# A change to a kernel

A Trainium2 kernel in raw Bass. Each change is traced through the code before it is run; then its result is given, and at the end why.

## The inputs

From the reference program:

~~~python
D_MODEL = 1024
BATCH = 1
SEQ = 512
DEPTH = 2
N_EVEN = (DEPTH + 1) // 2
N_ODD = DEPTH // 2
D_FF = 2816
RMS_EPS = 1e-6
ROPE_THETA = 10000.0
GLA_HEADS = 4
GLA_DK = 64
GLA_DV = 128
GLA_GATE_RANK = 16
GLA_GATE_TAU = 16.0
GLA_CHUNK = 64
POOL_WINDOWS = (2, 4, 8, 16)
POOL_GROUPS = 4
POOL_GROUP_DIM = 128
POOL_DIM = POOL_GROUPS * POOL_GROUP_DIM
ATT_HEADS = 8
ATT_KV_HEADS = 2
ATT_HEAD_DIM = 128
IDX_HEADS = 4
IDX_DIM = 64
TOPK_MAX = 256
Q_BLOCK = 128
EVEN_SIZES = (GLA_HEADS * GLA_DK, GLA_HEADS * GLA_DK, GLA_HEADS * GLA_DV, GLA_HEADS * GLA_DV, GLA_GATE_RANK, POOL_DIM)
EVEN_IN = sum(EVEN_SIZES)
EVEN_SPLITS = tuple(int(s) for s in np.cumsum(EVEN_SIZES)[:-1])
EVEN_MIX = GLA_HEADS * GLA_DV + POOL_DIM
ODD_SIZES = (ATT_HEADS * ATT_HEAD_DIM, ATT_KV_HEADS * ATT_HEAD_DIM, ATT_KV_HEADS * ATT_HEAD_DIM, IDX_HEADS * IDX_DIM, IDX_DIM, IDX_HEADS)
ODD_IN = sum(ODD_SIZES)
ODD_SPLITS = tuple(int(s) for s in np.cumsum(ODD_SIZES)[:-1])
CHUNK = 64
def setup_inputs(seed=0):
    out = dict(first_inputs(seed))
    for name, value in second_inputs(seed + 1).items():
        if name != "x":
            out[name + "_2"] = value
    return out
def setup_inputs(seed=0):
    import zlib
    import numpy as np
    out = dict(_drawn_inputs(seed))
    spreads = {}
    factors = {'ffn1_norm': 3.213,
     'ffn2_norm': 4.175,
     'gla_out_norm': 14.901,
     'pool_scale': 10.645,
     'final_norm': 2.782,
     'ada_b_2': 3.18,
     'a_norm_w_2': 3.113,
     'b_qn_w_2': 8.0,
     'b_kn_w_2': 8.0}
    for name, (base, spread) in spreads.items():
        noise = np.random.default_rng([zlib.crc32(name.encode()), seed]).standard_normal(out[name].shape)
        drawn = base * np.exp(spread * noise) if base else spread * noise
        out[name] = __import__('jax').numpy.asarray(drawn.astype(out[name].dtype))
    for name, factor in factors.items():
        out[name] = (out[name] * factor).astype(out[name].dtype)
    return out
~~~

## The kernel

This version passes the check below. Parts that the changes do not touch are left out, as marked.

~~~python
from contextlib import ExitStack
import concourse.bass as bass
from concourse import mybir
ALU = mybir.AluOpType
ACT = mybir.ActivationFunctionType
AX = mybir.AxisListType
F32 = mybir.dt.float32
F32R = mybir.dt.float32r
I32 = mybir.dt.int32
P = 128
T = 512
D = 1024
# ... lines 13 to 67 left out
    def __init__(self, sem, names, lead=0):
        self.sem, self.names, self.n, self.lead = sem, list(names), len(names), lead
# ... lines 70 to 76 left out
    def after(self, name, turn=0):
# ... lines 78 to 82 left out
def first_and_second_block(nc, a, out):
    with ExitStack() as ctx:
        def sem(name):
            return ctx.enter_context(nc.semaphore(name))
# ... lines 87 to 89 left out
            cursor[0] += -(-cols * 4 // 32) * 32
            return nc.alloc_sbuf_tensor_at(name, [parts, cols], dt, offset=at)
        hres = sb("hres", KT * T)
        x_hi, x_lo = sb("x_hi", KT * T, F32R), sb("x_lo", KT * T, F32R)
        w_raw = [sb(f"w_raw{s}", D) for s in range(RAW)]
        w_hi = [sb(f"w_hi{s}", D, F32R) for s in range(SPLIT)]
        w_lo = [sb(f"w_lo{s}", D, F32R) for s in range(SPLIT)]
        sumsq, rstd = sb("sumsq", T), sb("rstd", T)
        arena = cursor[0]
        cursor[0] += 48 * T * 4
        def tile(name, k, n=1, dt=F32):
            assert k + n <= 48
            return nc.alloc_sbuf_tensor_at(name, [P, n * T], dt, offset=arena + k * T * 4)
        h_hi, h_lo = tile("h_hi", 0, FT, F32R), tile("h_lo", FT, FT, F32R)
        gate_s = [tile(f"gate_s{s}", 44 + s) for s in range(2)]
        prod = [tile(f"prod{s}", 46 + s) for s in range(2)]
        xn = [tile(f"xn{s}", 4 + s) for s in range(2)]
        sq = [tile(f"sq{k}", 46 + k) for k in range(2)]
        diag = [tile(f"diag{k}", 44 + k) for k in range(2)]
        sq_w = [tile(f"sq_w{k}", 44 + k) for k in range(2)]
        sumsq_w = rstd
        ada_lo = sumsq
        ident_r, ones_r, causal_r = sb("ident_r", P, F32R), sb("ones_r", P, F32R), sb("causal_r", P, F32R)
        fox_pick = sb("fox_pick", FOX_HEADS)
        eye16, own_block = sb("eye16", INV_BLOCK), sb("own_block", INV_PART // INV_BLOCK)
        ident, ones, ones64 = sb("ident", P), sb("ones", P), sb("ones64", P)
        swap128, swap64 = sb("swap128", P), sb("swap64", P)
        not_above, in_block, off_block = sb("not_above", P), sb("in_block", P), sb("off_block", P)
        par = sb("par", 3 * P)
        ada_hi = nc.alloc_sbuf_tensor_at("ada_hi", [P, T], F32, offset=cursor[0])
        chunk_T = sb("chunk_T", P)
        gate_w = sb("gate_w", 256, parts=16)
        gla_cols = sb("gla_cols", 8 * GLA_CH)
        inv_count = sb("inv_count", 16 * POOL_GROUPS)
        ada_sum_at = cursor[0]
        ada_sum = [nc.alloc_sbuf_tensor_at(f"ada_sum{k}", [P, P], F32, offset=cursor[0] + k * P * 4) for k in range(4)]
        pool_w = sb("pool_w", POOL_GROUPS * P)
        small = sb("small", 80)
        eps_c, half_pi, nfox_b, dt_b, neg_a, eps2_c, eps_qk = (small[:, k:k + 1] for k in range(7))
        scale_qk = small[:, 7:8]
        std4, rs4 = (small[:, 56 + 8 * k:64 + 8 * k] for k in range(2))
        cond = sb("cond", KT)
        mod = sb("mod", ADA_P)
        gain2 = sb("gain2", 3 * KT)
        sw = sb("sw", KT)
        assert cursor[0] <= 229344, cursor[0]
        stage_rows = [tile(f"stage_rows{k}", 16 + k) for k in range(3)]
        x_part = tile("x_part", 4, KT)
        t_hi = [tile(f"t_hi{c}", FT + 14 + 2 * c, 2, F32R) for c in range(4)]
        t_lo = [tile(f"t_lo{c}", 14 + 2 * c, 2, F32R) for c in range(4)]
        w_both, w_all = tile("w_both", 13), tile("w_all", FT + 13)
        p7_copy = [sumsq[:, 0:HT], sumsq[:, HT:T]]
        x_in = tile("x_in", 0, 8)
        causal = tile("causal", 20)[:, 0:P]
        bank = [ctx.enter_context(nc.psum_tensor(f"bank{k}", [P, T], F32)) for k in range(8)]
        w_loaded = [sem(f"w_loaded{s}") for s in range(RAW)]
        part_loaded = sem("part_loaded")
        w_hi_done = sem("w_hi_done")
        w_lo_done = sem("w_lo_done")
        block_done = sem("block_done")
        tile_free = sem("tile_free")
        x_loaded, x_turned, x_taken = [sem(f"x_loaded{h}") for h in range(2)], sem("x_turned"), sem("x_taken")
        rows_loaded, params_loaded, rows_zeroed = sem("rows_loaded"), sem("params_loaded"), sem("rows_zeroed")
        rows_turned, rows_taken = sem("rows_turned"), sem("rows_taken")
        consts_made, gain_loaded = sem("consts_made"), sem("gain_loaded")
        eps_made, cond_made = sem("eps_made"), sem("cond_made")
        squared, sum_added = sem("squared"), sem("sum_added")
        squared_w, sum_added_w, sw_made, sw_squared = sem("squared_w"), sem("sum_added_w"), sem("sw_made"), sem("sw_squared")
        mean_done, std_done, rs_done = sem("mean_done"), sem("std_done"), sem("rs_done")
        diag_done, rstd_in_bank, rstd_done = sem("diag_done"), sem("rstd_in_bank"), sem("rstd_done")
        final_in_bank = sem("final_in_bank")
        weighted_done, shift_log, total_log = sem("weighted_done"), sem("shift_log"), sem("total_log")
        xn_done, x_hi_done, x_ready = sem("xn_done"), sem("x_hi_done"), sem("x_ready")
        silu_done, prod_done = sem("silu_done"), sem("prod_done")
        h_hi_done, h_ready = sem("h_hi_done"), sem("h_ready")
        ada_made, ada_added, ada_summed = sem("ada_made"), sem("ada_added"), sem("ada_summed")
        part_made, part_added, part_hi, part_lo = sem("part_made"), sem("part_added"), sem("part_hi"), sem("part_lo")
        left_hi, both_hi, row_hi, low_hi, all_hi = (sem(f"{n}_hi") for n in ("left", "both", "row", "low", "all"))
        left_lo, both_lo, row_lo, low_lo, all_lo = (sem(f"{n}_lo") for n in ("left", "both", "row", "low", "all"))
        both_added, three_added, low_added, all_added = (sem(f"{n}_added") for n in ("both", "three", "low", "all"))
# ... lines 170 to 175 stand in the diff
        out_normed, out_turned, out_stored = (sem(n) for n in ("out_normed", "out_turned", "out_stored"))
        out_taken = [sem(f"out_taken{h}") for h in range(2)]
        block = ctx.enter_context(nc.Block())
        pe_, act_, dve_, pool_, sp_ = nc.tensor, nc.scalar, nc.vector, nc.gpsimd, nc.sync
        def load_raw(sp, raw, src, i=0, n=0, cols=(0, P), kts=KT):
            sp.wait_ge(w_lo_done, raw + 1 + i * n)
            dst = w_raw[raw % RAW].rearrange("p (k c) -> p k c", c=P)[:, 0:kts, cols[0]:cols[1]]
            sp.dma_start(dst, src).then_inc(w_loaded[raw % RAW], 16)
        def load(sp, b, src, i=0, n=0, cols=(0, P), kts=KT):
            load_raw(sp, raw_of(b), src, i, n, cols, kts)
        def load_parts(sp, b, before, parts):
            raw = raw_of(b)
            sp.wait_ge(w_lo_done, raw + 1)
            for k, (src, (c0, c1)) in enumerate(parts):
                dst = w_raw[raw % RAW].rearrange("p (k c) -> p k c", c=P)[:, :, c0:c1]
                if k < len(parts) - 1:
                    sp.dma_start(dst, src).then_inc(part_loaded, 16)
                    sp.wait_ge(part_loaded, 16 * (before + k + 1))
                else:
                    sp.dma_start(dst, src).then_inc(w_loaded[raw % RAW], 16)
        def loaded(raw, i=0, n=0):
            return w_loaded[raw % RAW], 16 * (raw // RAW + 1) + i * (16 * n // RAW)
        def split_hi(act, b, i=0, n=0, raws=None):
            raw = raw_of(b)
            act.wait_ge(*loaded(raw, i, n if raws is None else raws))
            act.wait_ge(block_done, b + 1 + i * n)
            act.activation(w_hi[b % SPLIT][:], w_raw[raw % RAW][:], ACT.Copy).then_inc(w_hi_done, 1)
        def split_lo(dve, b, i=0, n=0):
            dve.wait_ge(w_hi_done, b + 1 + i * n)
            s = b % SPLIT
            dve.tensor_tensor(w_lo[s][:], w_raw[raw_of(b) % RAW][:], w_hi[s][:].bitcast(F32), ALU.subtract).then_inc(w_lo_done, 1)
        def products(pe, b, out, rhs_hi, rhs_lo, kts, first, last, i=0, n=0, part=None, parts=2, raws=None, low=None):
            if not part:
                pe.wait_ge(w_lo_done, RAW + raw_of(b) + 1 + i * (n if raws is None else raws))
            s = b % SPLIT
            for kk, kt in enumerate(kts):
                if part is not None and kk // (KT // parts) != part:
                    continue
                w = slice(kk * P, kk * P + P)
                for m, (lhs, rhs) in enumerate(((w_hi[s], rhs_hi), (w_hi[s], rhs_lo), (w_lo[s], rhs_hi))):
                    if low is not None and m == 1:
                        pe.wait_ge(x_ready, low)
                    mm = pe.matmul(out, lhs[:, w], rhs(kt), start=first and kk == 0 and m == 0,
                                   stop=last and kk == len(kts) - 1 and m == 2)
            if part is None or part == parts - 1:
                mm.then_inc(block_done, 1)
        def x_of(buf):
            return lambda kt: buf[:, kt * T:kt * T + T]
        def weight_cols(w, i, k0=0, k1=KT):
            return w.rearrange("(k p) n -> p k n", p=P)[:, k0:k1, i]
        def in_turns(eng, count, body):
            turns = count // 4
            if turns > 1:
                with eng.Fori(0, turns) as i:
                    for u in range(4):
                        body(u, i, 4)
            else:
                turns = 0
            for u in range(4 * turns, count):
                body(u, 0, 0)
        def project_sp(sp, w, b0, count, col0):
            in_turns(sp, count, lambda u, i, n: load(sp, b0 + u, weight_cols(w, bass.ds(col0 + u * P + i * (n * P), P)), i, n))
        def project_act(act, b0, count):
            in_turns(act, count, lambda u, i, n: split_hi(act, b0 + u + AHEAD, i, n))
        def project_pe(pe, run, b0, t0, count, r=None, begun=0):
            def one(u, i, n, part=None):
                if not part:
                    pe.wait_ge(tile_free, t0 + u + 1 + i * n)
                products(pe, b0 + u, bank[(t0 + u) % BANKS][:], x_of(x_hi), x_of(x_lo), range(KT), True, True, i, n, part)
            if not begun:
                first_product(pe, run, b0, t0)
                begun = 1
            if r in BY_TOKEN:
                mean_pe(pe, r)
            for u in range(begun, min(count, 4)):
                if u == begun and r is not None:
                    one(u, 0, 0, 0)
                    if r in BY_TOKEN:
                        spread_pe(pe, r)
                    else:
# ... lines 256 to 288 left out
        def down_act(act, b0, kts, after, begun=0):
# ... lines 290 to 306 left out
        def down_dve(dve, b0, t0, kts, scale, after=None, begun=0):
# ... lines 308 to 611 left out
        def ffn_act(act, f, r, after, gain=None):
# ... lines 613 to 636 left out
        def ffn_dve(dve, f, r, after, first=None):
# ... lines 638 to 674 left out
        def seven(f):
            return SEVEN.index(f) * SEVEN_N
# ... lines 677 to 688 left out
        LEFT_H, RIGHT_H = slice(0, T), slice(T, 2 * T)
        def seven_sp(sp, f, n, src):
            raw = raw_of(seven_block(f, n))
            c = seven(f) + n - 2
# ... lines 693 to 736 left out
            for k in range(4):
                w = slice(h * T + k * P, h * T + k * P + P)
                for m, (lhs, rhs) in enumerate(((hi, x_h), (hi, x_l), (lo, x_h))):
                    mm = pe.matmul(out, lhs[:, w], rhs[:, k, :], start=first and k == 0 and m == 0, stop=k == 3 and m == 2, skip_group_check=True)
            return mm
        def part_pair(m):
            return fourths(t_hi[m]), fourths(t_lo[m])
        def own_pair(k, t):
            return quarter(x_hi, k, t), quarter(x_lo, k, t)
        def first_and_seventh_pe(pe, f, n, which):
            c = seven(f) + n
            A, B = seven_banks(f, n)
            if which == 1:
                if n >= 2:
                    pe.wait_ge(first_taken, c - 1)
                    pe.wait_ge(last_joined, c - 1)
                else:
                    pe.wait_ge(tile_free, seven_tile(f, n) + 1)
                pe.wait_ge(left_lo, c + 1)
                seven_group(pe, slot_of(f, 1), 1, own_pair(0, T1), A[:, T1], True).then_inc(p1_done, 1)
            else:
                if n == 0:
                    pe.wait_ge(part_lo, 4 * SEVEN.index(f) + 4)
                pe.wait_ge(both_lo, c + 1)
                seven_group(pe, slot_of(f, 2), 0, part_pair(0), A[:, T2]).then_inc(p7_done, 1)
        def last_pe(pe, f, n):
            c = seven(f) + n
            pe.wait_ge(all_lo, c + 1)
            pe.wait_ge(last_joined, c + 1)
            pe.wait_ge(tile_free, BANKS + seven_tile(f, n) + 1)
            seven_group(pe, slot_of(f, 1), 0, own_pair(1, T2), seven_banks(f, n)[1][:, T1]).then_inc(p3_done, 1)
        def seven_pe(pe, f, one):
            one(7, part=0)
            first_and_seventh_pe(pe, f, 0, 7)
            one(7, part=1)
            for n in range(SEVEN_N):
                c = seven(f) + n
                A, B = seven_banks(f, n)
                pe.wait_ge(row_lo, c + 1)
                pe.wait_ge(p1_copied, c + 1)
                seven_group(pe, slot_of(f, 0), 0, part_pair(2), B[:, T1])
                pe.wait_ge(p7_copied, c + 1)
                seven_group(pe, slot_of(f, 0), 1, own_pair(1, T1), A[:, T1]).then_inc(p2_done, 1)
                if n:
                    last_pe(pe, f, n - 1)
                if n + 1 < SEVEN_N:
                    first_and_seventh_pe(pe, f, n + 1, 1)
                    first_and_seventh_pe(pe, f, n + 1, 7)
                pe.wait_ge(low_lo, c + 1)
                pe.wait_ge(p7_joined, c + 1)
                seven_group(pe, slot_of(f, 3), 0, part_pair(1), B[:, T1])
                seven_group(pe, slot_of(f, 3), 1, part_pair(3), B[:, T2]).then_inc(p4_done, 1)
            pe.sem_inc(block_done, 2 * SEVEN_N)
            o = 2 * (SEVEN_AT + SEVEN_N)
            one(o, part=0)
            last_pe(pe, f, SEVEN_N - 1)
            one(o, part=1)
        def left_act(act, f, n):
            b = seven_block(f, n)
            act.wait_ge(*loaded(raw_of(b)))
            if n:
                act.wait_ge(p1_done, seven(f) + n)
            else:
                act.wait_ge(block_done, b - 3 + SPLIT + 1)
            act.activation(w_hi[slot_of(f, 1)][:, RIGHT_H], w_raw[raw_of(b) % RAW][:, LEFT_H], ACT.Copy).then_inc(left_hi, 1)
        def both_act(act, f, n):
            c = seven(f) + n
            act.wait_ge(both_added, c + 1)
            if n:
                act.wait_ge(p7_done, c)
            else:
                act.wait_ge(block_done, seven_block(f, 0) - 2 + SPLIT + 1)
            act.activation(w_hi[slot_of(f, 2)][:, LEFT_H], w_both[:], ACT.Copy).then_inc(both_hi, 1)
        def row_act(act, f, n):
            c, b = seven(f) + n, seven_block(f, n)
            act.wait_ge(three_added, c + 1)
            if n:
                act.wait_ge(p2_done, c)
            else:
                act.wait_ge(block_done, b - 4 + SPLIT + 1)
# ... lines 817 to 823 stand in the diff
                act.wait_ge(block_done, b - 1 + SPLIT + 1)
            act.activation(w_hi[slot_of(f, 3)][:], w_raw[(raw_of(b) + 1) % RAW][:], ACT.Copy).then_inc(low_hi, 1)
        def all_act(act, f, n):
            c = seven(f) + n
            act.wait_ge(all_added, c + 1)
            if n:
                act.wait_ge(p3_done, c)
            act.activation(w_hi[slot_of(f, 1)][:, LEFT_H], w_all[:], ACT.Copy).then_inc(all_hi, 1)
        def copy_act(act, f, n):
            A, B = seven_banks(f, n)
            act.wait_ge(p7_done, seven(f) + n + 1)
            act.wait_ge(tile_free, seven_tile(f, n) + 2)
            act.activation(B[:, T1], A[:, T1], ACT.Copy).then_inc(p1_copied, 1)
            if n >= 2:
                act.wait_ge(last_joined, seven(f) + n - 1)
            act.activation(p7_copy[n % 2], A[:, T2], ACT.Copy).then_inc(p7_copied, 1)
        def seven_silu(act, f, n):
            s = (SEVEN_AT + n) % 2
            act.wait_ge(tile_free, BANKS + seven_tile(f, n) + 2)
            act.activation(gate_s[s][:], gate_s[s][:], ACT.Silu).then_inc(silu_done, 1)
        def seven_h_hi(act, f, n):
            act.wait_ge(prod_done, seven_pair(f, n))
            act.activation(h_hi[:, col(SEVEN_AT + n)], prod[(SEVEN_AT + n) % 2][:], ACT.Copy).then_inc(h_hi_done, 1)
        def next_hi(act, f, k):
            b = seven_block(f, SEVEN_N) + k
            c = seven(f) + SEVEN_N
            act.wait_ge(*loaded(raw_of(b)))
            act.wait_ge((p2_done, p3_done, p7_done, p4_done)[k], c)
            act.activation(w_hi[b % SPLIT][:], w_raw[raw_of(b) % RAW][:], ACT.Copy).then_inc(w_hi_done, 1)
        def seven_act(act, f):
            o0 = 2 * SEVEN_AT - 4
            pair = FT * f + SEVEN_AT - 1
            def silu(s):
                act.wait_ge(tile_free, BANKS + BASE[f"ffn{f}"][1] + o0 + 2 * s + 1)
                act.activation(gate_s[s][:], gate_s[s][:], ACT.Silu).then_inc(silu_done, 1)
            def high(s):
                act.wait_ge(prod_done, pair + s)
                act.activation(h_hi[:, col(SEVEN_AT - 2 + s)], prod[s][:], ACT.Copy).then_inc(h_hi_done, 1)
            silu(0)
            left_act(act, f, 0)
            high(0)
            both_act(act, f, 0)
            row_act(act, f, 0)
            silu(1)
            left_act(act, f, 1)
            copy_act(act, f, 0)
            both_act(act, f, 1)
            low_act(act, f, 0)
            high(1)
            for n in range(SEVEN_N):
                if n + 1 < SEVEN_N:
                    row_act(act, f, n + 1)
                else:
                    act.sem_inc(w_hi_done, 2 * SEVEN_N)
                    next_hi(act, f, 0)
                all_act(act, f, n)
                if n:
                    seven_silu(act, f, n - 1)
                if n + 2 < SEVEN_N:
                    left_act(act, f, n + 2)
                if n + 1 < SEVEN_N:
                    copy_act(act, f, n + 1)
                if n:
                    seven_h_hi(act, f, n - 1)
                if n + 1 < SEVEN_N:
                    low_act(act, f, n + 1)
                if n + 2 < SEVEN_N:
                    both_act(act, f, n + 2)
            next_hi(act, f, 1)
            seven_silu(act, f, SEVEN_N - 1)
            next_hi(act, f, 2)
            seven_h_hi(act, f, SEVEN_N - 1)
            next_hi(act, f, 3)
        def left_dve(dve, f, n):
            dve.wait_ge(left_hi, seven(f) + n + 1)
            k = slot_of(f, 1)
            dve.tensor_tensor(w_lo[k][:, RIGHT_H], w_raw[raw_of(seven_block(f, n)) % RAW][:, LEFT_H], w_hi[k][:, RIGHT_H].bitcast(F32),
                              ALU.subtract).then_inc(left_lo, 1)
        def both_dve(dve, f, n):
            dve.wait_ge(both_hi, seven(f) + n + 1)
            k = slot_of(f, 2)
            dve.tensor_tensor(w_lo[k][:, LEFT_H], w_both[:], w_hi[k][:, LEFT_H].bitcast(F32), ALU.subtract).then_inc(both_lo, 1)
        def row_dve(dve, f, n):
            dve.wait_ge(row_hi, seven(f) + n + 1)
            k = slot_of(f, 0)
            dve.tensor_tensor(w_lo[k][:], w_raw[raw_of(seven_block(f, n)) % RAW][:], w_hi[k][:].bitcast(F32), ALU.subtract).then_inc(row_lo, 1)
        def low_dve(dve, f, n):
            dve.wait_ge(low_hi, seven(f) + n + 1)
            k = slot_of(f, 3)
            dve.tensor_tensor(w_lo[k][:], w_raw[(raw_of(seven_block(f, n)) + 1) % RAW][:], w_hi[k][:].bitcast(F32), ALU.subtract).then_inc(low_lo, 1)
        def all_dve(dve, f, n):
            dve.wait_ge(all_hi, seven(f) + n + 1)
            k = slot_of(f, 1)
            dve.tensor_tensor(w_lo[k][:, LEFT_H], w_all[:], w_hi[k][:, LEFT_H].bitcast(F32), ALU.subtract).then_inc(all_lo, 1)
        def last_dve(dve, f, n):
            s = (SEVEN_AT + n) % 2
            A, B = seven_banks(f, n)
            dve.wait_ge(p4_done, seven(f) + n + 1)
            dve.tensor_tensor(prod[s][:, T2], B[:, T1], p7_copy[n % 2], ALU.add).then_inc(last_joined, 1)
            dve.scalar_tensor_tensor(prod[s][:, T1], B[:, T2], -1.0, rstd[:, T1], ALU.mult, ALU.mult).then_inc(tile_free, 1)
        def join_dve(dve, f, n):
            s = (SEVEN_AT + n) % 2
            A, B = seven_banks(f, n)
            dve.wait_ge(p2_done, seven(f) + n + 1)
            dve.wait_ge(p7_copied, seven(f) + n + 1)
            dve.tensor_tensor(B[:, T2], B[:, T1], p7_copy[n % 2], ALU.add).then_inc(p7_joined, 1)
            dve.tensor_tensor(gate_s[s][:, T1], A[:, T1], rstd[:, T1], ALU.mult).then_inc(first_taken, 1)
        def gate_dve(dve, f, n):
            s = (SEVEN_AT + n) % 2
            dve.wait_ge(p3_done, seven(f) + n + 1)
            dve.tensor_tensor(gate_s[s][:, T2], seven_banks(f, n)[1][:, T1], rstd[:, T2], ALU.mult).then_inc(tile_free, 1)
        def up_dve(dve, f, n):
            s = (SEVEN_AT + n) % 2
            dve.wait_ge(last_joined, seven(f) + n + 1)
            dve.scalar_tensor_tensor(prod[s][:, T2], prod[s][:, T2], -1.0, rstd[:, T2], ALU.mult, ALU.mult).then_inc(up_scaled, 1)
        def product_dve(dve, f, n):
            s = (SEVEN_AT + n) % 2
            dve.wait_ge(silu_done, seven_pair(f, n))
            dve.wait_ge(up_scaled, seven(f) + n + 1)
            dve.tensor_tensor(prod[s][:], prod[s][:], gate_s[s][:], ALU.mult).then_inc(prod_done, 1)
        def h_lo_dve(dve, f, n):
            h = col(SEVEN_AT + n)
            dve.wait_ge(h_hi_done, seven_pair(f, n))
            dve.tensor_tensor(h_lo[:, h], prod[(SEVEN_AT + n) % 2][:], h_hi[:, h].bitcast(F32), ALU.subtract).then_inc(h_ready, 1)
        def seven_dve(dve, f):
            b0, t0 = BASE[f"ffn{f}"]
            o0 = 2 * SEVEN_AT - 4
            pair = FT * f + SEVEN_AT - 1
            def gate(s):
                o = o0 + 2 * s
                dve.wait_ge(block_done, SPLIT + b0 + o + 1)
                dve.tensor_tensor(gate_s[s][:], bank[(t0 + o) % BANKS][:], rstd[:], ALU.mult).then_inc(tile_free, 1)
            def up(s):
                o = o0 + 2 * s + 1
                dve.wait_ge(block_done, SPLIT + b0 + o + 1)
                dve.tensor_tensor(prod[s][:], bank[(t0 + o) % BANKS][:], rstd[:], ALU.mult).then_inc(tile_free, 1)
            def product(s):
                dve.wait_ge(silu_done, pair + s)
                dve.wait_ge(tile_free, BANKS + t0 + o0 + 2 * s + 2)
                dve.tensor_tensor(prod[s][:], prod[s][:], gate_s[s][:], ALU.mult).then_inc(prod_done, 1)
            def low(s):
                h = col(SEVEN_AT - 2 + s)
                dve.wait_ge(h_hi_done, pair + s)
                dve.tensor_tensor(h_lo[:, h], prod[s][:], h_hi[:, h].bitcast(F32), ALU.subtract).then_inc(h_ready, 1)
            split_lo(dve, b0 + 2 * SEVEN_AT - 1)
            gate(0)
            left_dve(dve, f, 0)
            up(0)
            product(0)
            both_dve(dve, f, 0)
            low(0)
            row_dve(dve, f, 0)
            gate(1)
            left_dve(dve, f, 1)
            up(1)
            product(1)
            both_dve(dve, f, 1)
            for n in range(SEVEN_N):
                if n:
                    last_dve(dve, f, n - 1)
                low_dve(dve, f, n)
                if n == 0:
                    low(1)
                if n and n + 1 < SEVEN_N:
                    both_dve(dve, f, n + 1)
                join_dve(dve, f, n)
                if n + 1 < SEVEN_N:
                    row_dve(dve, f, n + 1)
                else:
                    dve.sem_inc(w_lo_done, 2 * SEVEN_N)
                    split_lo(dve, seven_block(f, SEVEN_N))
                if n:
                    gate_dve(dve, f, n - 1)
                all_dve(dve, f, n)
                if n:
                    up_dve(dve, f, n - 1)
                if n + 2 < SEVEN_N:
                    left_dve(dve, f, n + 2)
                if n:
                    product_dve(dve, f, n - 1)
                    h_lo_dve(dve, f, n - 1)
            n = SEVEN_N - 1
            last_dve(dve, f, n)
            gate_dve(dve, f, n)
            up_dve(dve, f, n)
            split_lo(dve, seven_block(f, SEVEN_N) + 1)
            product_dve(dve, f, n)
            split_lo(dve, seven_block(f, SEVEN_N) + 2)
            h_lo_dve(dve, f, n)
        def both_pool(pool, f, n):
            c, raw = seven(f) + n, raw_of(seven_block(f, n))
            pool.wait_ge(*loaded(raw))
            pool.wait_ge(*loaded(raw + 1))
            if n:
                pool.wait_ge(both_lo, c)
            pool.tensor_tensor(w_both[:], w_raw[raw % RAW][:, LEFT_H], w_raw[(raw + 1) % RAW][:, LEFT_H], ALU.add).then_inc(both_added, 1)
        def three_pool(pool, f, n):
            c, raw = seven(f) + n, raw_of(seven_block(f, n))
            pool.wait_ge(left_lo, c + 1)
            pool.wait_ge(both_added, c + 1)
            pool.tensor_tensor(w_raw[raw % RAW][:, LEFT_H], w_both[:], w_raw[(raw + 1) % RAW][:, RIGHT_H], ALU.add).then_inc(three_added, 1)
# ... lines 1025 to 1031 stand in the diff
            if n:
                pool.wait_ge(all_lo, c)
            w = w_raw[raw % RAW]
            pool.tensor_tensor(w_all[:], w[:, LEFT_H], w[:, RIGHT_H], ALU.add).then_inc(all_added, 1)
        def seven_pool(pool, f):
            parts_pool(pool, f)
            for n in range(2):
                both_pool(pool, f, n)
                three_pool(pool, f, n)
                low_pool(pool, f, n)
                if n == 0:
                    all_pool(pool, f, 0)
            for n in range(SEVEN_N - 1):
                all_pool(pool, f, n + 1)
                if n + 2 < SEVEN_N:
                    both_pool(pool, f, n + 2)
                    three_pool(pool, f, n + 2)
                    low_pool(pool, f, n + 2)
        def gla_windows(g):
            return [f"{n}{d}_{g}" for d in range(g + 1) for n in ("head", "sum")] + [f"cnt{g}", f"rest{g}", f"less{g}"]
        gla_qkvg = tile("gla_qkvg", 9, 12)
        gla_v_all = tile("gla_v_all", 41, TT)
        GLA_BLOCKS = ("a", "k0", "k1", "q0", "q1", "v0", "v1", "v2", "v3", "u3", "u2", "u1", "u0", "g0", "g1", "g2", "g3")
        GLA_COL = {"q": 0, "k": 256, "v": 512, "g": 1024, "a": 1536, "u": 1552}
        class Gla:
            b0, t0 = BASE["gla"]
            a_lr = tile("gla_a_lr", 8)
            q, k, v, g = ([gla_qkvg[:, n * T:n * T + T] for n in range(n0, n1)] for n0, n1 in ((0, 2), (2, 4), (4, 8), (8, 12)))
            u = [tile(f"gla_u{n}", (21, 30, 31, 32)[n]) for n in range(4)]
            zb, az, cum, rel = ([tile(f"gla_{n}{m}", 33 + 2 * k + m) for m in range(2)]
                                for k, n in enumerate(("zb", "az", "cum", "rel")))
            v_tok = [gla_v_all[:, k * T:k * T + T] for k in range(TT)]
            k_tok = [tile(f"gla_k_tok{m}", 45 + m) for m in range(2)]
            states = [tile(f"gla_states{m}", 33 + 2 * m, 2) for m in range(2)]
            probs = [tile(f"gla_probs{h}", h) for h in range(4)]
            o_sq, o_rs, o_n = [tile(f"gla_o_sq{h}", 39 + h) for h in range(2)], [tile(f"gla_o_rs{h}", (37, 38, 45, 46)[h]) for h in range(4)], v
            reset = tile("gla_reset", 47)
            win = [tile(f"gla_win{m}", 24 + m) for m in range(2)]
            e_mid, e_end, e_all, end = ([gla_cols[:, (2 * k + m) * GLA_CH:(2 * k + m + 1) * GLA_CH] for m in range(2)] for k in range(4))
            run_s, add_s = tile("gla_state", 22)[:, 0:P], tile("gla_add", 23)[:, 0:P]
            pe = Steps(sem("gla_pe"), ["z0", "z1", "vt0", "vt1", "kt0", "kt1", "vt2", "kv00", "kv01", "vt3", "sc0", "sc1", "sc2", "kv10", "kv11", "sc3",
                                       "o0", "o1", "sum0", "sum1", "o2", "pw3", "pw2", "o3", "sum2", "sum3", "pw1", "pw0"])
            act = Steps(sem("gla_act"), ["zb0", "az0", "zb1", "az1", "ez0", "ez1", "lz0", "lz1"]
                        + [f"{n}{m}" for m in range(2) for n in ("eq", "ek", "e_mid", "e_all", "e_end")]
                        + ["vt0", "vt1", "kt0", "kt1", "vt2", "vt3", "sq0", "sq1", "oc0", "oc1", "ln0", "ln1", "sq2", "sq3", "oc2", "oc3", "hi7", "hi6", "ln2", "ln3"]
                        + [f"rs{h}" for h in range(4)] + ["hi5", "hi4"] + [f"silu{h}" for h in range(4)] + ["hi0", "hi1", "hi2", "hi3"])
            dve = Steps(sem("gla_dve"), [f"{n}{m}" for m in range(2) for n in ("la", "cum", "rel", "end")]
                        + ["q0", "k0", "q1", "k1"]
                        + [f"{n}0{c}" for c in range(3) for n in ("add", "state", "scaled")] + ["pr0"]
                        + [f"{n}0{c}" for c in range(3, GLA_CH - 1) for n in ("add", "state", "scaled")] + ["pr1", "pr2"]
                        + [f"{n}1{c}" for c in range(4) for n in ("add", "state", "scaled")] + ["pr3"]
                        + [f"{n}1{c}" for c in range(4, GLA_CH - 1) for n in ("add", "state", "scaled")]
                        + ["pw3", "pw2", "lo7", "lo6", "pw1", "pw0"] + [f"on{h}" for h in range(4)] + ["lo5", "lo4"]
                        + [f"og{h}" for h in range(4)] + [f"lo{h}" for h in range(4)])
            pool = Steps(sem("gla_pool"), ["ones", "reset"] + [n for g in (3, 2, 1, 0) for n in gla_windows(g)])
            def out(h):
                return Gla.o_n[h] if h < 4 else Gla.u[h - 4]
        def gla_block(n):
            return Gla.b0 + GLA_BLOCKS.index(n)
        def gla_bank(n):
            return bank[(Gla.t0 + GLA_BLOCKS.index(n)) % BANKS]
        def gla_taken(n):
            return tile_free, BANKS + Gla.t0 + GLA_BLOCKS.index(n) + 1
        def gla_sp(sp):
            w, b0 = a["even_w_in"][0], Gla.b0
            for n in GLA_BLOCKS:
                if n == "a":
                    load(sp, b0, weight_cols(w, slice(GLA_COL["a"], GLA_COL["a"] + 16)), cols=(0, 16))
                else:
                    c = GLA_COL[n[0]] + int(n[1]) * P
                    load(sp, gla_block(n), weight_cols(w, slice(c, c + P)))
            down_sp(sp, a["even_w_out"][0], b0 + GLA_P, KT)
        def c3(x):
            return x[:, :].rearrange("p (c j) -> p c j", j=GLA_CHUNK)
        def gla_pe(pe, run, r):
            G, s = Gla, Gla.pe
            def project(n, part=None):
                if not part:
                    pe.wait_ge(tile_free, G.t0 + GLA_BLOCKS.index(n) + 1)
                products(pe, gla_block(n), gla_bank(n)[:], x_of(x_hi), x_of(x_lo), range(KT), True, True, part=part, parts=4)
# ... lines 1112 to 2914 left out
        def fox_dve(dve, after):
# ... lines 2916 to 2919 left out
            for n in range(16):
# ... lines 2921 to 2927 left out
                if n == 9:
# ... lines 2929 to 2934 left out
                    for q in (32, 96):
                        low = dve.scalar_tensor_tensor(F.c_parts[q:q + 32, :], F.cum[q:q + 32, :], -(FOX_DH ** 0.5), F.hi48[q:q + 32, :].bitcast(F32),
# ... lines 2937 to 3308 left out
~~~

## The check

Each version is built for the chip and then run in the instruction-level simulator with its race detector on. The run must end, and the outputs must be finite and agree with the reference within bounds. A version can fail by a data race, a semaphore race, a deadlock, NaN or inf, wrong values, a read of memory that it has not written, or a refusal by the build. The simulator fills memory that was never written with NaN and refuses most reads of bytes that still belong to an earlier tile.

## Change 1, to the kernel above

~~~diff
--- before.py
+++ after.py
@@ -170,6 +170,7 @@
         p1_done, p7_done, p2_done, p3_done, p4_done = (sem(f"p{n}_done") for n in (1, 7, 2, 3, 4))
         p1_copied, p7_copied, p7_joined, first_taken, last_joined, up_scaled = (
             sem(n) for n in ("p1_copied", "p7_copied", "p7_joined", "first_taken", "last_joined", "up_scaled"))
+        low_sum = [sem(f"low_sum{k}") for k in range(2)]
         normed = sem("normed")
         mod_done = sem("mod_done")
         gain_done = sem("gain_done")
@@ -817,7 +818,7 @@
             act.activation(w_hi[slot_of(f, 0)][:], w_raw[raw_of(b) % RAW][:], ACT.Copy).then_inc(row_hi, 1)
         def low_act(act, f, n):
             c, b = seven(f) + n, seven_block(f, n)
-            act.wait_ge(low_added, c + 1)
+            act.wait_ge(low_sum[n % 2], 16 * (c // 2 + 1))
             if n:
                 act.wait_ge(p4_done, c)
             else:
@@ -1025,7 +1026,8 @@
         def low_pool(pool, f, n):
             raw = raw_of(seven_block(f, n)) + 1
             w = w_raw[raw % RAW]
-            pool.tensor_tensor(w[:, LEFT_H], w[:, LEFT_H], w[:, RIGHT_H], ALU.add).then_inc(low_added, 1)
+            pool.wait_ge(both_added, seven(f) + n + 1)
+            pool.dma_start(w[:, LEFT_H], w[:, RIGHT_H], accum_op=ALU.add).then_inc(low_sum[n % 2], 16)
         def all_pool(pool, f, n):
             c, raw = seven(f) + n, raw_of(seven_block(f, n))
             pool.wait_ge(three_added, c + 1)
~~~

### Trace

1. The diff, in order.
 - Hunk 1 adds two semaphores, `low_sum[0]` and `low_sum[1]`.
 - Hunk 2 changes the wait in `low_act` from `low_added >= c + 1` to `low_sum[n % 2] >= 16 * (c // 2 + 1)`.
 - Hunk 3 turns the Pool add over `w_raw[(raw + 1) % RAW]` into a GpSimd-issued accumulating DMA. Its source is columns 512:1024 and its destination columns 0:512. A wait on `both_added` comes first, and completion adds 16.

2. Is the operand form legal? Both sides are SBUF, fp32, 128 partitions by 512 contiguous elements, with no cast and disjoint halves. The Trainium skill's DMA section ties accumulate-during-DMA to the software path, which is GpSimd, the engine used here. The sum LEFT + RIGHT is the same value as before. No destination element is named twice.

3. Does the descriptor scratch still have room? The skill's SBUF page reserves 16 KiB per partition for it, while the assert allows 229344 of 229376 bytes. The start of `cursor` is left out.
 - `16 * n // RAW` must be 16 per turn of four, so RAW = 4; four slots give SPLIT = 4.
 - Large buffers: 16384 + 32768 + 16384 + 32768 + 4096 + 98304 = 200704.
 - The constants come to roughly 12 KiB, some of their sizes being unseen, so about 213000 in all.
 - Adding 16384 gives about 229300, near the asserted bound. That fits a cursor starting above a reserved scratch, but the exact total cannot be formed. Nothing printed shows an overlap.

4. Do the bytes exist before the DMA touches them? `both_pool` waits `loaded(raw)` and `loaded(raw + 1)` and then increments `both_added`. The DMA waits `both_added >= seven(f) + n + 1`. Trip f index 0, n = 0 waits 1, n = 1 waits 2, and a middle n = 4 waits 5. Only Pool increments it, once per trip. The load is therefore complete, and `both_pool`'s read of LEFT has finished before LEFT is overwritten.

5. Does `three_pool` collide with the DMA? It reads RIGHT of slot raw+1, which the DMA also only reads. It writes LEFT of slot raw, a different buffer. `all_pool` reads slot raw, judged by its use of `three_added` and the row sum; its `w` is `w_raw[raw % RAW]`. No overlap appears.

6. Formerly `low_added` followed `three_pool` on Pool. Can Act now run ahead of `three_pool`, letting slot raw+1 be reloaded under its read? `row_act(0)` stands before `low_act(0)`, and `row_act(n + 1)` before `low_act(n + 1)`. `row_act` waits `three_added >= c + 1`. So every `low_hi` and `low_lo` still implies that `three_pool(n)` completed.

7. Do the counts fit across a second `f`? This needs `seven(f)` even, so SEVEN_N must be even.
 - `row_act` at n = 0 waits for block b-4, so slot 0 is b mod 4.
 - `next_hi` with k = 0 writes slot (b + 2*SEVEN_N) mod 4 and waits `p2_done`, the release of `slot_of(f, 0)`.
 - These agree only if 2*SEVEN_N is a multiple of 4, so SEVEN_N is even.
 - Then c and n share parity. c = 0 waits 16 on sem 0, c = 1 waits 16 on sem 1, c = 2 waits 32 on sem 0. The last trip, and the next f's first with c = SEVEN_N, each count exactly their own DMA.

8. Can two DMAs on one semaphore be in flight, so that partial increments mix? `low_pool(n + 2)` follows `all_pool(n + 1)`, which waits `all_lo >= seven(f) + n + 1`. That comes from `all_dve(n)` after `all_act(n)`, and Act passed `low_act(n)` earlier. The full 16 for n had thus arrived and its wait had passed. The other parity has its own semaphore.

9. Readers after the DMA: `low_act` reads all of slot raw+1 after the full count, and `low_dve` follows through `low_hi`. The reload waits in `seven_sp` are left out. If they rest on `low_lo`, the DMA is included. Any unseen wait on `low_added` would hang, but none is printed.

10. Deadlock? The added wait is met by an instruction earlier on the same Pool queue, `both_pool(n)`, which does not depend on `low_pool(n)`. No cycle forms.

11. Weighing: the riskiest access is the DMA's read-modify-write of LEFT against `both_pool`'s read and the later Act read. The first is closed by `pool.wait_ge(both_added, seven(f) + n + 1)`, the second by `act.wait_ge(low_sum[n % 2], 16 * (c // 2 + 1))`. What remains open is the scratch space, the unseen reload waits and the semaphore total. The forecast is a pass.

Verdict before the run: it passes the check (chance of passing: 77 in 100).

### Result

The version passed the check.

## Why change 1 passed

A near version failed with a semaphore race:

~~~text
SemaphoreRace: Pool (I-1924) increments semaphore 164:low_added from 16 to 32 and is not ordered after Activation (I-3243)'s wait for it >= 16, which can be met by Pool (I-1913) (incremented it to 16) and also by this update: on hardware the wait may pass after either.
~~~

From that version to this one:

~~~diff
--- before.py
+++ after.py
@@ -171,4 +171,5 @@
         p1_copied, p7_copied, p7_joined, first_taken, last_joined, up_scaled = (
             sem(n) for n in ("p1_copied", "p7_copied", "p7_joined", "first_taken", "last_joined", "up_scaled"))
+        low_sum = [sem(f"low_sum{k}") for k in range(2)]
         normed = sem("normed")
         mod_done = sem("mod_done")
@@ -818,5 +819,5 @@
         def low_act(act, f, n):
             c, b = seven(f) + n, seven_block(f, n)
-            act.wait_ge(low_added, 16 * (c + 1))
+            act.wait_ge(low_sum[n % 2], 16 * (c // 2 + 1))
             if n:
                 act.wait_ge(p4_done, c)
@@ -1027,5 +1028,5 @@
             w = w_raw[raw % RAW]
             pool.wait_ge(both_added, seven(f) + n + 1)
-            pool.dma_start(w[:, LEFT_H], w[:, RIGHT_H], accum_op=ALU.add).then_inc(low_added, 16)
+            pool.dma_start(w[:, LEFT_H], w[:, RIGHT_H], accum_op=ALU.add).then_inc(low_sum[n % 2], 16)
         def all_pool(pool, f, n):
             c, raw = seven(f) + n, raw_of(seven_block(f, n))
~~~

The change could most easily have broken where two accumulating DMAs are in flight. `seven_pool` issues `low_pool` for n = 0 and n = 1 before anything makes Pool wait for `low_act`. `all_pool(0)` carries no `all_lo` wait.

The near version put both on `low_added`. Its message shows Activation's wait for 16 (that value fits `low_act` with c = 0) and Pool's update from 16 to 32, not ordered after it, likely the DMA of n = 1. The skill's DMA page gives the same rule: a completion arrives as separate engine increments, so two transfers sharing one semaphore can fill each other's count.

`low_sum[n % 2]` with `16 * (c // 2 + 1)` separates them: c = 0 waits 16 on the first, c = 1 waits 16 on the second, c = 2 waits 32 on the first.

Reuse of one parity within an `f` is ordered too. `low_pool(2)` follows `all_pool(1)`, whose `pool.wait_ge(all_lo, c)` needs `all_dve(0)`, hence `all_act(0)`, which stands after `low_act(0)` on Activation. The bytes of LEFT are kept by `pool.wait_ge(both_added, seven(f) + n + 1)`, behind which the loads and `both_pool`'s read are complete.

The trace in hindsight. The forecast was right. Step 8 decided it: the two-apart chain through `all_lo`, with the other parity on its own semaphore, is the protection that the near version lacked for adjacent trips.

Step 8 covers reuse within one `f` only. The order from one `f`'s last waits to the next `f`'s first DMA is not traced, though printed lines give it: `three_pool(f, 0)` stands before `low_pool(f, 0)` on Pool and waits `left_lo >= c + 1`, which needs `left_act(f, 0)`, and that follows every `low_act` of the earlier `f` on Activation. Step 7 infers an even SEVEN_N from the slot reuse, since its value is not printed. Step 3 guesses the constants' total, and its reason for RAW = 4 is not forced: in `i * (16 * n // RAW)` RAW = 2 would give 32 per turn of four, which is also two loads of 16 per slot.

The simulator pass settles the left-out reload waits, the unseen users of `low_added` and the semaphore total as far as the check goes. It does not settle the scratch space on a chip: not run.

To carry over. When a compute instruction that increments by 1 becomes a DMA that increments by 16, find how many such DMAs can be in flight at once. Give each its own semaphore, and trace the chain that orders the next DMA on the same one after the earlier wait, or after the increments which that wait counted.
